# A change to a kernel

A Trainium2 kernel in raw Bass. Each change is traced through the code before it is run; then its result is given, and at the end why.

## The inputs

From the reference program:

~~~python
D_MODEL = 1024
BATCH = 1
SEQ = 256
DEPTH = 2
D_MIX = D_MODEL
CONV_W = D_MIX // 4
CONV_K = 31
POOL_W = D_MIX // 4
POOL_WINDOWS = (2, 4, 8, 16)
POOL_G = 4
POOL_GW = POOL_W // POOL_G
HEAD_DIM = 64
ATTN_W = D_MIX // 2
N_HEADS = ATTN_W // HEAD_DIM
IDX_HEADS = 4
IDX_DIM = 64
TOPK_MAX = 256
Q_BLOCK = 128
ROPE_THETA = 10000.0
PLE_DIM = 256
EPS = 1e-6
SPLITS = (CONV_W, CONV_W, CONV_W,
          POOL_W, POOL_W,
          ATTN_W, ATTN_W, ATTN_W, ATTN_W,
          IDX_HEADS * IDX_DIM, IDX_DIM, IDX_HEADS)
D_IN = 3 * CONV_W + 2 * POOL_W + 4 * ATTN_W + IDX_HEADS * IDX_DIM + IDX_DIM + IDX_HEADS
CTX_LEN = 256
GRID_W = 64
NEG_INF = -1e30
GLA_HEADS = 6
GLA_DK = 32
GLA_DV = 64
GLA_LOWRANK = 16
GLA_TAU = 16.0
GLA_CHUNK = 16
ROPE_BASE = 10000.0
SC_WIDTH = 256
SC_GROUPS = 4
NA_HEADS = 6
NA_DH = 64
NA_WIN_ROWS = 8
NA_WIN_COLS = 16
FFN_DIM = 2816
GLA_QK = GLA_HEADS * GLA_DK
GLA_V = GLA_HEADS * GLA_DV
NA_W = NA_HEADS * NA_DH
_drawn_inputs = setup_inputs
def setup_inputs(seed=0):
    out = dict(first_inputs(seed))
    for name, value in second_inputs(seed + 1).items():
        if name != "x":
            out[name + "_2"] = value
    return out
def setup_inputs(seed=0):
    import zlib
    import numpy as np
    out = dict(_drawn_inputs(seed))
    spreads = {}
    factors = {'conv_dw_b': 4.73,
     'conv_ln_b': 8.0,
     'conv_pw_b': 5.814,
     'pool_b': 6.271,
     'gla_wg2_fw_2': 2.916,
     'gla_bg_fw_2': 8.0,
     'gla_wg2_bw_2': 2.872,
     'gla_bg_bw_2': 8.0,
     'gla_norm_g_2': 6.386,
     'sc_conv_b_2': 8.0,
     'na_rpb_2': 64.0,
     'ffn_conv_b_2': 7.119,
     'norm_ffn_g_2': 2.962}
    for name, (base, spread) in spreads.items():
        noise = np.random.default_rng([zlib.crc32(name.encode()), seed]).standard_normal(out[name].shape)
        drawn = base * np.exp(spread * noise) if base else spread * noise
        out[name] = __import__('jax').numpy.asarray(drawn.astype(out[name].dtype))
    for name, factor in factors.items():
        out[name] = (out[name] * factor).astype(out[name].dtype)
    return out
~~~

## The kernel

This version passes the check below. Parts that the changes do not touch are left out, as marked.

~~~python
from contextlib import ExitStack
import numpy as np
import concourse.bass as bass
from concourse import mybir
F32 = mybir.dt.float32
F32R = mybir.dt.float32r
ALU = mybir.AluOpType
ACT = mybir.ActivationFunctionType
AX_X = mybir.AxisListType.X
P = 128
T = 256
TC = 512
TT = T // P
NTOK = TC // P
D = 1024
KS = D // P
DEPTH = 2
UNIT = 1024
EPS = 1e-6
CONV_W, CONV_K, POOL_W = 256, 31, 256
POOL_WINDOWS = (2, 4, 8, 16)
HD, NH1 = 64, 8
IDXH = 4
TOPK = T // 4
PLE = 256
TILES1 = ["kiwi"] + ["qi"] * 2 + ["val"] * 2 + ["glu"] * 2 + ["qa"] * 2 + ["ka"] * 2 + ["qb"] * 2 + ["kb"] * 2 + \
    ["pin"] * 2 + ["agate"] * 4 + ["cgate"] * 2 + ["pgate"] * 2
Z1 = {n: TILES1.index(n) for n in TILES1}
NZ1 = len(TILES1)
NATIVE_TILES = range(Z1["kb"], Z1["cgate"])
ATTEND_FROM = 14
ROPES1 = (("kiwi", 1), ("qi", 2), ("qa", 2), ("ka", 2), ("qb", 2), ("kb", 2))
ROTATE_AT = {2: 0, 3: 1, 9: 2, 11: 3, 13: 4, 15: 5}
INDEX_AT = 5
ROWS1 = (2, 4, 7, 10)
# ... lines 36 to 44 stand in the diff
ITEMS1 = [(pr, qt, P * (qt + 1)) for qt in range(TT) for pr in range(NH1 // 2)]
Y_ORDER = (4, 5, 6, 7, 2, 3, 0, 1)
GH, GDK, GDV = 6, 32, 64
NAH = 6
FFN = 2816
FT = FFN // P
CH = 32
NCH = P // CH
CAP = float(np.float32(np.exp(80.0)))
TILES2 = ["gqa", "gka", "gqk", "glr"] + ["scb"] * 2 + ["scc"] * 2 + ["scx"] * 2 + ["r"] * 3 + \
    ["nk"] * 3 + ["nq"] * 3
Z2 = {n: TILES2.index(n) for n in TILES2}
NZ2 = len(TILES2)
NFIRST = 4
LAT_ONLY = ("nq", "r", "scb", "scc", "scx")
VW = 384
def param_columns():
    cols, at = {}, 0
    def add(name, n):
        nonlocal at
        cols[name] = at
        at += n
    for l in range(DEPTH):
        for name, n in (("norm", KS), ("bin", NZ1), ("dww", 2 * CONV_K), ("dwb", 2), ("lng", 2), ("lnb", 2),
                        ("pwb", 2), ("poolb", 2), ("pools", 2), ("bv", 4)):
            add(f"{name}{l}", n)
    add("fin1", KS)
    for l in range(DEPTH):
        for name, n in (("nmix", KS), ("nffn", KS), ("bada", 48), ("glag", 1), ("scw", 6), ("scbias", 2),
                        ("fw", 3 * 2 * FT), ("fb", 2 * FT)):
            add(f"{name}{l}", n)
    add("fin2", KS)
    add("cvec", 2 * KS)
    return cols, at
PC, NPC = param_columns()
ROW_U = 4
ROW_TILES = 12
ROWS2 = (0, 2)
FIRST_OUT_AT = ({7: (0,), 8: (1,), 9: (2,), 10: (3,), 11: (4,)}, {6: (0, 1), 7: (2, 3), 8: (4,)})
DOT_TILES = range(5, 24)
DOTS_FIRST = 20
# ... lines 86 to 90 left out
def stream():
    widths, native, beside = [], [], []
    def add(ws, unsplit=False):
# ... lines 94 to 99 left out
    for l in range(DEPTH):
        add([UNIT] * 4)
        for t in range(NZ1):
            add([UNIT], t in NATIVE_TILES)
# ... lines 104 to 144 left out
def build(nc, ws, prm, crep, cc, c1, c2, xt, ptin, mat1, wgp, nab, out):
    with ExitStack() as ctx:
        sems = {}
        def S(name):
            if name not in sems:
                sems[name] = ctx.enter_context(nc.semaphore(name))
            return sems[name]
        def sb(stack, name, shape, dt=F32):
            return stack.enter_context(nc.sbuf_tensor(name, shape, dt))
        X = sb(ctx, "X", [P, KS, TC])
        NHI = sb(ctx, "NHI", [P, KS, TC], F32R)
        NLO = sb(ctx, "NLO", [P, KS, TC], F32R)
        RAWB = sb(ctx, "RAWB", [P, RAW, UNIT])
        WHI = sb(ctx, "WHI", [P, SPL, UNIT], F32R)
        WLO = sb(ctx, "WLO", [P, SPL, UNIT], F32R)
        CST = sb(ctx, "CST", [P, NCC])
        PRM = sb(ctx, "PRM", [P, NPC])
        MOD = sb(ctx, "MOD", [P, DEPTH, 48, 2])
        GM = sb(ctx, "GM", [P, KS, 2])
        CV2 = sb(ctx, "CV2", [P, KS, 40])
        ROWS = sb(ctx, "ROWS", [P, 512])
        GR = sb(ctx, "GR", [P, 4, 2 * TT])
        PICK = sb(ctx, "PICK", [P, 2 * NTOK - 1])
        def cst(name):
            a, n = CC[name]
            return CST[:, a:a + n]
        def prm_col(name, i=0, n=1):
            a = PC[name] + i
            return PRM[:, a:a + n]
        st = ExitStack()
        K1 = sb(st, "K1", [P, NC1])
        V1 = sb(st, "V1", [P, TT, 512])
        M1 = sb(st, "M1", [P, 768])
        PLEH = sb(st, "PLEH", [P, 2, 2, T], F32R)
        PIN = sb(st, "PIN", [P, 2, T])
        RT = sb(st, "RT", [P, 512])
        WI = sb(st, "WI", [P, TT, IDXH])
        RL = sb(st, "RL", [P, 2, T])
        SC = sb(st, "SC", [P, TT, T])
        MB = sb(st, "MB", [P, TT, T])
        M8 = sb(st, "M8", [P, 8])
        L1 = sb(st, "L1", [P, 3, 2, T])
        PT1 = sb(st, "PT1", [P, 2, 2, T])
        ST1 = sb(st, "ST1", [P, 3, 4, 2])
        OB = sb(st, "OB", [P, 4, T])
# ... lines 190 to 195 stand in the diff
        PL = sb(st, "PL", [P, KS, T])
        PB = sb(st, "PB", [P, 2])
        GT1 = sb(st, "GT1", [P, 8, T])
        SG = sb(st, "SG", [P, 2, T])
        Y1 = sb(st, "Y1", [P, KS, T])
        MS1 = sb(st, "MS1", [P, 4, T])
        PICK2 = sb(st, "PICK2", [P, KS, 6])
        RC = sb(st, "RC", [P, T])
        GF = sb(st, "GF", [P, KS])
        end = ExitStack()
        Z = sb(end, "Z", [P, NZ1, T])
        end.close()
        end = ExitStack()
        ZH = sb(end, "ZH", [P, KS, T], F32R)
        ZL = sb(end, "ZL", [P, KS, T], F32R)
        TBC = sb(end, "TBC", [P, KS, T])
        end.close()
        st.close()
        mix = ExitStack()
        K2 = sb(mix, "K2", [P, NC2])
        ZB = sb(mix, "ZB", [P, NZ2, TC])
        V2 = sb(mix, "V2", [P, 4, 2 * VW])
        AM = sb(mix, "AM", [P, TC])
        OM = sb(mix, "OM", [P, 3, TC])
        GS = sb(mix, "GS", [P, 4, 24])
        st = ExitStack()
        WG = sb(st, "WG", [64, 192])
        MR = sb(st, "MR", [P, 3, 21])
        EK = sb(st, "EK", [P, 4 * 1184])
        GQ = sb(st, "GQ", [P, 3072])
        BK = sb(st, "BK", [P, 3072])
        end = ExitStack()
        CREP1 = sb(end, "CREP1", [P, 2, D])
        DP1 = sb(end, "DP1", [P, D])
        end.close()
        EQ = sb(st, "EQ", [P, 3, TC])
        QX = sb(st, "QX", [P, 1024])
        EQ0 = sb(st, "EQ0", [P, 3, T])
        st.close()
        st = ExitStack()
# ... lines 236 to 242 left out
        st = ExitStack()
# ... lines 244 to 246 left out
        st = ExitStack()
# ... lines 248 to 305 left out
            def nth(self, name, k=1):
                self.seen[name] = self.seen.get(name, 0) + k
                return self.seen[name]
# ... lines 309 to 321 left out
        def _(sp):
            def load_x(k):
                sp.dma_start(X[:, 2 * k:2 * k + 2, 0:T], xt[:, 2 * k:2 * k + 2, 0:T]).then_inc(S(f"ld_x{k}"), 16)
            load_x(0)
            for u in range(NU):
                if u in (1, 2):
                    load_x(u + u - 1)
                    if u == 1:
                        load_x(2)
                if u >= RAW:
                    w = ORDER[u - RAW]
                    if w == DOT:
                        sp.wait_ge(S("dot_summed"), DOTTED[D_AT.index(u - RAW) + 1])
                    elif w == ROW:
                        sp.wait_ge(S("row_done"), R_AT.index(u - RAW) + 1)
                    elif NATIVE[w]:
                        sp.wait_ge(S("unit_done"), w + 1)
                    else:
                        sp.wait_ge(S("lo_ready"), SPLIT_NO[w] + 1)
                n = UNIT if ORDER[u] < 0 else WIDTHS[ORDER[u]]
                sp.dma_start(RAWB[:, u % RAW, 0:n], ws[u, :, 0:n]).then_inc(S(f"raw{u % RAW}"), 16)
            for k in range(0, KS, 2):
                sp.wait_ge(S("x_new"), KS * (DEPTH + 1) + k + 2)
                sp.dma_start(out[:, k:k + 2, :], X[:, k:k + 2, 0:T]).then_inc(S("stored"), 16)
            sp.wait_ge(S("stored"), 16 * KS // 2)
        @block.gpsimd
        def _(pool):
            me = Side(pool, "pool")
            nc.gpsimd.memset(CV2[:], 0.0).then_inc(S("cv_zeroed"), 1)
            pool.wait_ge(S("ld_x1"), 16)
            pool.dma_start(CST[:], cc).then_inc(S("ld_cst"), 16)
            pool.dma_start(PRM[:, KS:], prm[:, KS:]).then_inc(S("ld_prm"), 16)
            for l in range(DEPTH):
                if l > 0:
                    pool.wait_ge(S("x_new"), me.nth("x_new", KS))
                if l == 0:
                    pool.wait_ge(S("ms_ready"), 1)
                pool.dma_start(M1[:], mat1[l]).then_inc(S("ld_p1"), 16)
                pool.dma_start(PIN[:], ptin[l]).then_inc(S("ld_p1"), 16)
                if l == 0:
# ... lines 362 to 367 stand in the diff
                pool.wait_ge(S("z_freed"), NZ1 * (l + 1))
            me.seen["z_freed"] = NZ1 * DEPTH
            pool.wait_ge(S("x_split"), me.nth("x_split", KS * DEPTH))
            pool.wait_ge(S("s_freed"), me.nth("s_freed", 2 * len(ITEMS1) * DEPTH))
            pool.wait_ge(S("y_split"), me.nth("y_split", KS * DEPTH))
            for l in range(DEPTH):
                pool.wait_ge(S("x_split"), me.nth("x_split", KS))
                if l == 0:
                    pool.dma_start(CREP1[:], crep).then_inc(S("ld_crep"), 16)
                pool.dma_start(K2[:], c2).then_inc(S("ld_c2"), 16)
                pool.dma_start(WG[:], wgp[l]).then_inc(S("ld_c2"), 16)
                nt = 4 if l < DEPTH - 1 else 2
                nc.gpsimd.memset(keys(1, 1, nt)[:, :, 0:CH], -1.0e30)
                nc.gpsimd.memset(EK[:, 672 * nt:1184 * nt], -1.0e30)
                if l == 0:
                    pool.wait_ge(S("dot_summed"), DOTTED[DOTS_FIRST])
                nc.gpsimd.memset(QX[:, 512:1024], 0.0).then_inc(S("pads_set"), 1)
                pool.wait_ge(S("b_ready"), me.nth("b_ready", 3))
                nc.gpsimd.memset(GQ[:], 0.0).then_inc(S("pool_chain"), 1)
                pool.wait_ge(S("pool_chain"), me.nth("pool_chain"))
                pool.wait_ge(S("eq_ready"), me.nth("eq_ready"))
                for i in range(nt):
                    if i >= 2:
                        pool.wait_ge(S("a_ready"), me.nth("a_ready", 3))
                    for h in range(4):
                        r = slice(32 * h, 32 * h + 32)
                        q = QD[r, i % 2, :, :].rearrange("p j (c h t) -> p j c h t", c=NCH, h=4)[:, :, :, h, :]
                        ins = nc.gpsimd.tensor_copy(q, EQ[r, :, i * P:(i + 1) * P].rearrange("p j (c t) -> p j c t", c=NCH))
                    ins.then_inc(S("qd_ready"), 1)
                pool.wait_ge(S("a_ready"), me.nth("a_ready", 6))
                nc.gpsimd.memset(NB[:, :, :, :, T:], 0.0).then_inc(S("nb_zeroed"), 1)
                per_pair = 2 * TT * (2 if l < DEPTH - 1 else 1)
                for pr in range(NAH // 2):
                    if pr >= 2:
                        pool.wait_ge(S("s_freed"), me.nth("s_freed", per_pair))
                    for e in range(2):
                        pool.dma_start(NB[:, pr % 2, e, :, 0:T], nab[l, 2 * pr + e]).then_inc(S(f"ld_nb{pr % 2}"), 16)
                if l == 0:
                    pool.wait_ge(S("wo_freed"), KS * DEPTH + 1)
                    pool.dma_start(CREP2[:], crep).then_inc(S("ld_crep"), 16)
# ... lines 408 to 411 left out
        def _(pe):
# ... lines 413 to 657 left out
            for l in range(DEPTH):
# ... lines 659 to 670 left out
                def rotate(g):
                    name, k = ROPES1[g]
                    z, b = Z1[name], 4 + g // 5
# ... lines 674 to 676 left out
                    ins = nc.tensor.matmul(bank[b][:, 0:k * T], c1v("perm"),
                                           Z[:, z:z + k, :].rearrange("p a t -> p (a t)"), start=True, stop=True)
                    ins.then_inc(S("rot_ready"), 1)
                    read_by(b, "rot_freed")
                def head_weights():
                    pe.wait_ge(S("z_freed"), zb + Z1["kiwi"] + 1)
                    for qt in range(TT):
                        if 6 + qt in held:
                            pe.wait_ge(*held[6 + qt])
                        ins = nc.tensor.transpose(bank[6 + qt][:, 0:P], Z[:, Z1["kiwi"], qt * P:(qt + 1) * P], cst("ident"))
                        ins.then_inc(S("wi_ready"), 1)
                        read_by(6 + qt, "wi_freed")
                def index(i):
# ... lines 690 to 693 left out
                    ins = nc.tensor.matmul(bank[b][:, 0:nk], Z[half(h), Z1["qi"] + h // 2, qt * P:(qt + 1) * P],
                                           Z[half(h), Z1["kiwi"], 0:nk], start=True, stop=True)
                    ins.then_inc(S("idx_ready"), 1)
                    read_by(b, "idx_freed")
                def attend(k):
                    n = len(ITEMS1)
                    if k < n:
# ... lines 701 to 703 left out
                        q, c = (Z1["qa"], Z1["ka"])[0:2] if pr < 2 else (Z1["qb"], Z1["kb"])
# ... lines 705 to 707 left out
                        for e in range(2):
                            ins = nc.tensor.matmul(bank[2 + e][:, 0:nk], Z[half(e), q + pr % 2, qt * P:(qt + 1) * P],
                                                   Z[half(e), c + pr % 2, 0:nk], start=True, stop=True)
# ... lines 711 to 739 left out
                def pool_turn():
                    pe.wait_ge(S("z_freed"), zb + Z1["pin"] + 2)
                    if 5 in held:
                        pe.wait_ge(*held[5])
                    for t in range(TT):
                        for m in range(2):
                            ins = nc.tensor.transpose(bank[5][:, t * T + m * P:t * T + (m + 1) * P],
                                                      Z[:, Z1["pin"] + m, t * P:(t + 1) * P], cst("ident"))
# ... lines 748 to 768 left out
                def channel_mean(b, src, given, freed):
                    pe.wait_ge(S(given), me.nth(given))
                    if b in held:
                        pe.wait_ge(*held[b])
                    for k in range(2):
                        ins = nc.tensor.matmul(bank[b][:, 0:T], cst("ones256"), src[:, k, :], start=(k == 0), stop=(k == 1))
                    ins.then_inc(S("cstat_ready"), 1)
                    read_by(b, freed)
                def conv_mix():
                    pe.wait_ge(S("conv_silu"), me.nth("conv_silu"))
                    for m in range(2):
                        if 6 + m in held:
                            pe.wait_ge(*held[6 + m])
                        for k in range(2):
                            ins = nc.tensor.matmul(bank[6 + m][:, 0:T], M1[:, k * T + m * P:k * T + (m + 1) * P], CV[:, k, :],
# ... lines 784 to 788 left out
                    for j in range(4):
                        b = me.next_tile()
                        if b in held:
                            pe.wait_ge(*held[b])
                        for k in range(2):
                            w = slice((2 * j + k) * P, (2 * j + k + 1) * P)
                            nc.tensor.matmul(bank[b][:, 0:T], hi[:, w], PLEH[:, 0, k, :], start=(k == 0), stop=False)
                            nc.tensor.matmul(bank[b][:, 0:T], hi[:, w], PLEH[:, 1, k, :], start=False, stop=False)
                            ins = nc.tensor.matmul(bank[b][:, 0:T], lo[:, w], PLEH[:, 0, k, :], start=False, stop=(k == 1))
                        ins.then_inc(S("unit_done" if j == 3 else "ple_ready"), 1)
                        read_by(b, "ple_freed")
                for t in range(NZ1):
                    b = t % 4 if t < ATTEND_FROM - 1 else t % 2
                    if t < UNDIVIDED:
                        fm(KS, T, x_lat, "zr_ready", b=b)
                        made["z_freed"] = made.get("z_freed", 0) + 1
                    elif t in NATIVE_TILES:
                        native(b, "z_freed")
                    else:
                        fm(KS, T, x_new, "z_freed", "x_split" if t == UNDIVIDED else None, b=b)
                    if t in ROWS1:
                        i = ROWS1.index(t)
                        pe.wait_ge(S("c_ready"), 1)
                        rows(5, 4 * (i % 2), 4 * (i % 2) + 4, i // 2, 2)
                    if t == ROW_GROUP_AT:
                        columns(5, 2)
                    if t == 2:
                        pe.wait_ge(S("ld_c1"), 16)
                        head_weights()
                    if t in ROTATE_AT:
                        rotate(ROTATE_AT[t])
                    if t == INDEX_AT:
                        pe.wait_ge(S("qi_roped"), l + 1)
                        pe.wait_ge(S("ki_ready"), l + 1)
                    if INDEX_AT <= t < INDEX_AT + 4:
                        index(2 * (t - INDEX_AT))
                        index(2 * (t - INDEX_AT) + 1)
                    if l > 0 and t == CTX_SUMS_AT:
                        pe.wait_ge(S("csq_sum"), 2)
                        gathered_sums(PL, "csum_ready", "csum_eps")
                    if l > 0 and t == CTX_SUMS_AT + 2:
                        spread_scales("rc_tok", "rc_spread")
                        read_by(4, "rc_copied")
                    if t >= ATTEND_FROM:
                        attend(t - ATTEND_FROM)
                    if t == 17:
                        pool_turn()
                    if t == 19:
                        pool_means()
                    if t == 21:
                        pool_mix()
                    if t == 23:
                        channel_mean(4, CV, "conv_ready", "xc_ready")
                channel_mean(5, CT, "conv_sq", "cvar_eps")
                pe.wait_ge(S("ple_split"), l + 1)
                ple()
                ple()
                fm_side_by_side(2, T, x_lat, "wo_freed", "y_split", Y_ORDER, 6, conv_mix)
                for m in range(2, KS):
                    fm(KS, T, x_lat, "wo_freed")
                fm_side_by_side(2, T, x_mid, "gate_freed", "h_split")
                for m in range(2, KS):
                    fm(KS, T, x_mid, "gate_freed")
                    if l > 0 and m in (4, 6):
                        weighted_sums(m - 4)
            me.seen["z_freed"] = NZ1 * DEPTH
            me.seen["t_ready"] = KS * (DEPTH + 1)
            for l in range(DEPTH):
                uc = l < DEPTH - 1
                n, rhs = (TC, x_all) if uc else (T, x_lat)
                seqs = 2 if uc else 1
                if l == 0:
                    first_values()
                else:
                    spread_scales("r_tok", "r_spread", NTOK)
                    held[4] = (S("t_ready"), me.nth("t_ready", 2 * KS))
                    tm(4, VW, "x_split")
                def rotate(t):
                    b = 4 + t
                    if b in held:
                        pe.wait_ge(*held[b])
                    ins = nc.tensor.matmul(bank[b][:, 0:T], c2v("perm"), ZB[:, t, 0:T], start=True, stop=True)
                    ins.then_inc(S("rot_ready"), 1)
                    read_by(b, "rot_freed")
                def gates(i):
                    q, d, b = i // 2, i % 2, GATE_BANK[i]
                    if b in held:
                        pe.wait_ge(*held[b])
                    r = slice(32 * d, 32 * d + 17)
                    for t in range(2):
                        ins = nc.tensor.matmul(bank[b][:, t * 192:(t + 1) * 192],
                                               ZB[r, Z2["glr"], (2 * q + t) * P:(2 * q + t + 1) * P], WG[r, :],
                                               start=True, stop=True)
                    ins.then_inc(S("gate_ready"), 1)
                    read_by(b, "g_ready")
                def beside_values(u):
# ... lines 885 to 1116 left out
        def _(act):
# ... lines 1118 to 1184 left out
            def unscaled_hi(l, s):
                A(NHI[:, s, 0:T], X[:, s, 0:T], ACT.Identity, scale=prm_col(f"norm{l}", s)).then_inc(S("xh_ready"), 1)
            def split_hi(n, src, o, given, slabs=range(KS), first=0):
                for s in slabs:
                    act.wait_ge(S(given), me.nth(given))
                    A(NHI[:, first + s, o:o + n], src[:, s, 0:n]).then_inc(S("xh_ready"), 1)
# ... lines 1191 to 1219 left out
            for l in range(DEPTH):
# ... lines 1221 to 1272 left out
                def out(i):
                    for pr in (2 * i, 2 * i + 1):
                        ins = A(OB[:, pr, :], bank[6 + i][:, pr % 2 * T:(pr % 2 + 1) * T], ACT.Identity, bias=prm_col(f"bv{l}", pr))
                    ins.then_inc(S("o_freed"), 1)
                def silu(name, g0, n):
                    z = Z1[name]
                    act.wait_ge(S("z_freed"), zb + z + n)
                    for k in range(0, n, 2):
                        ins = A(GT1[:, g0 + k:g0 + k + 2, :], Z[:, z + k:z + k + 2, :], ACT.Silu)
# ... lines 1282 to 1284 left out
                for t in range(UNDIVIDED):
# ... lines 1286 to 1288 left out
                    A(Z[:, t, :], Z[:, t, :], ACT.Identity, bias=prm_col(f"bin{l}", t)).then_inc(S("z_freed"), 1)
                    if l == 0 and t == 1:
                        act.wait_ge(S("cv_zeroed"), 1)
                        A(CV2[:, :, 8:10], prm_col("cvec", 0, 2 * KS).rearrange("p (s c) -> p s c", c=2), ACT.Silu).then_inc(S("c_ready"), 1)
                    beside(t)
                for t in range(UNDIVIDED, NZ1):
                    if t == NZ1 - 1:
                        act.wait_ge(S("xc_ready"), me.nth("xc_ready"))
                        A(CT[:], CV[:], ACT.Square).then_inc(S("conv_sq"), 1)
                        split_to(me.u + 2 + AHEAD)
                    unit()
                    A(Z[:, t, :], bank[t % 4 if t < ATTEND_FROM - 1 else t % 2][:, 0:T], ACT.Identity,
                      bias=prm_col(f"bin{l}", t)).then_inc(S("z_freed"), 1)
                    if t == 6:
                        act.wait_ge(S("z_freed"), zb + Z1["glu"] + 2)
                        A(SG[:], Z[:, Z1["glu"]:Z1["glu"] + 2, :], ACT.Sigmoid).then_inc(S("glu_ready"), 1)
# ... lines 1305 to 1309 left out
                    if t == 3:
                        act.wait_ge(S("ki_roped"), l + 1)
                        A(Z[64:P, Z1["kiwi"], :], Z[0:64, Z1["kiwi"], :]).then_inc(S("ki_ready"), 1)
# ... lines 1313 to 1335 left out
                    if t == 22:
                        act.wait_ge(S("pw_ready"), me.nth("pw_ready"))
                        act.wait_ge(S("pb_ready"), l + 1)
                        for m in range(2):
                            ins = A(YP[:, m, :], bank[5][:, m * T:(m + 1) * T], ACT.Identity, bias=PB[:, m:m + 1],
                                    scale=prm_col(f"pools{l}", m))
                        ins.then_inc(S("yp_ready"), 1)
                    if t == 22:
                        act.wait_ge(S("pv_done"), 8 * l + 6)
                        out(0)
                        silu("agate", 4, 4)
                    if t == 23:
                        act.wait_ge(S("pv_done"), 8 * l + 8)
                        out(1)
                        silu("cgate", 0, 2)
# ... lines 1351 to 1368 left out
                for k in range(2):
                    ins = A(CV[:, k, :], CV[:, k, :], ACT.Silu, bias=prm_col(f"lnb{l}", k), scale=prm_col(f"lng{l}", k))
                ins.then_inc(S("conv_silu"), 1)
                for m in range(2):
                    act.wait_ge(S("pw_ready"), me.nth("pw_ready"))
                    A(CT[:, m, :], bank[6 + m][:, 0:T], ACT.Identity, bias=prm_col(f"pwb{l}", m)).then_inc(S("pw_freed"), 1)
# ... lines 1375 to 1383 left out
                for m in range(KS + 2):
# ... lines 1385 to 1388 left out
                    if m < KS:
                        A(SG[:, m % 2, :], bank[me.next_tile()][:, 0:T], ACT.Sigmoid).then_inc(S("gate_freed"), 1)
# ... lines 1391 to 1403 left out
            for l in range(DEPTH):
# ... lines 1405 to 1554 left out
                for p in range(FT + 2):
                    if p < FT:
                        for w in range(2):
# ... lines 1558 to 1561 left out
                            A(CF[:, w, p % 3, 0:n], bank[me.next_tile()][:, 0:n], ACT.Identity,
                              bias=prm_col(f"fb{l}", j), scale=prm_col(f"fw{l}", 2 * FT + j)).then_inc(S("centre_ready"), 1)
# ... lines 1564 to 1576 left out
        def _(dve):
# ... lines 1578 to 1600 left out
                    V.scalar_tensor_tensor(t, m, -0.5, g, ALU.mult, ALU.mult).then_inc(S("dve_chain"), 1)
                    dve.wait_ge(S("dve_chain"), me.nth("dve_chain"))
                    V.tensor_tensor(t, t, g, ALU.mult).then_inc(S("dve_chain"), 1)
# ... lines 1604 to 1627 left out
            def divide(l, t):
                dve.wait_ge(S("unit_done"), (4 + NZ1 + 2 + 2 * KS) * l + 4 + t + 1)
                V.tensor_tensor(Z[:, t, :], bank[t][:, 0:T], MS1[:, 3, :], ALU.mult).then_inc(S("zr_ready"), 1)
            def unscaled_lo(l, s):
                dve.wait_ge(S("xh_ready"), me.nth("xh_ready"))
                V.scalar_tensor_tensor(NLO[:, s, 0:T], X[:, s, 0:T], prm_col(f"norm{l}", s), NHI[:, s, 0:T].bitcast(F32),
                                       ALU.mult, ALU.subtract).then_inc(S("u_split"), 1)
            def split_lo(n, src, o, done, slabs=range(KS)):
                for s in slabs:
                    dve.wait_ge(S("xh_ready"), me.nth("xh_ready"))
                    V.tensor_tensor(NLO[:, s, o:o + n], src[:, s, 0:n], NHI[:, s, o:o + n].bitcast(F32), ALU.subtract).then_inc(S(done), 1)
            def modulation(b, tiles=1):
# ... lines 1640 to 1642 left out
                for i in range(tiles):
                    at = slice(first + 4 * i, first + 4 * i + 4)
                    made = bank[b][:, 0:8 * tiles].rearrange("p (j r c) -> p j r c", j=4, c=2)[:, :, i, :]
                    ins = V.tensor_tensor(MOD[:, l, at, :], made, bl(prm_col(f"bada{l}", at.start, 4), 2), ALU.add)
                ins.then_inc(S("mod_done"), 1)
            taken = [0]
            def dot():
# ... lines 1650 to 1656 left out
                for c in range(DOT_N[k]):
                    if k > 0 or c > 0:
                        dve.wait_ge(S("dot_summed"), me.nth("dot_summed"))
                    V.tensor_tensor_reduce(out=prod[:], in0=RAWB[:, u % RAW, :], in1=rep[:, c, :], scale=1.0,
                                                 scalar=prm_col(f"bada{l}", at), op0=ALU.mult, op1=ALU.add,
# ... lines 1662 to 1693 left out
            V.memset(UP[:, :, 0:CONV_K - 1], 0.0).then_inc(S("dve_chain"), 1)
            dve.wait_ge(S("dve_chain"), me.nth("dve_chain"))
            for l in range(DEPTH):
# ... lines 1697 to 1710 left out
                for s in range(KS + 1):
# ... lines 1712 to 1715 left out
                    if s < KS:
                        V.scalar_tensor_tensor(Y1[:, s, :], X[:, s, 0:T], prm_col(f"norm{l}", s), MS1[:, 3, :],
# ... lines 1718 to 1725 left out
                if l == 0:
                    dve.wait_ge(S("ld_prm"), 16)
                    V.scalar_tensor_tensor(PICK2[:, :, 3], prm_col("fin1", 0, KS), 1.0 / D, prm_col("fin1", 0, KS),
# ... lines 1729 to 1731 left out
                def rope(g, done):
                    name, k = ROPES1[g]
                    r = slice(0, P if k == 2 else 64)
                    z = Z[r, Z1[name]:Z1[name] + k, :]
                    rt = RT[r, 0:k * T].rearrange("p (a t) -> p a t", a=k)
                    dve.wait_ge(S("rot_ready"), me.nth("rot_ready"))
                    V.tensor_tensor(rt, bank[4 + g // 5][r, 0:k * T].rearrange("p (a t) -> p a t", a=k),
                                    bc(c1v("sin")[r, :], k), ALU.mult).then_inc(S("rot_freed"), 1)
                    V.tensor_tensor(z, z, bc(c1v("cos")[r, :], k), ALU.mult).then_inc(S("dve_chain"), 1)
                    dve.wait_ge(S("rot_freed"), me.nth("rot_freed"))
                    dve.wait_ge(S("dve_chain"), me.nth("dve_chain"))
                    V.tensor_tensor(z, z, rt, ALU.add).then_inc(S(done), 1)
                    dve.wait_ge(S(done), me.nth(done))
                def index(i):
                    qt, h = i // IDXH, i % IDXH
                    nk = P * (qt + 1)
                    dve.wait_ge(S("idx_freed"), me.nth("idx_freed"))
                    if h == 0:
                        ins = V.tensor_scalar(SC[:, qt, 0:nk], RL[:, i % 2, 0:nk], WI[:, qt, h:h + 1], None, ALU.mult)
                    else:
                        ins = V.scalar_tensor_tensor(SC[:, qt, 0:nk], RL[:, i % 2, 0:nk], WI[:, qt, h:h + 1],
                                                     SC[:, qt, 0:nk], ALU.mult, ALU.add)
                    ins.then_inc(S("rl_used"), 1)
                    dve.wait_ge(S("rl_used"), me.nth("rl_used"))
                def topk(qt, r0, r1):
                    nk = P * (qt + 1)
                    sc, causal = SC[:, qt, 0:nk], c1v("causal")[:, qt * T:qt * T + nk]
                    if r0 == 0:
                        V.tensor_tensor(sc, sc, causal, ALU.add).then_inc(S("dve_chain"), 1)
                        dve.wait_ge(S("dve_chain"), me.nth("dve_chain"))
                    for _ in range(r0, r1):
                        V.max(M8[:], sc).then_inc(S("dve_chain"), 1)
                        dve.wait_ge(S("dve_chain"), me.nth("dve_chain"))
                        V.match_replace(out=sc, in_to_replace=M8[:], in_values=sc, imm_value=-3.0e38).then_inc(S("dve_chain"), 1)
                        dve.wait_ge(S("dve_chain"), me.nth("dve_chain"))
                    if r1 == TOPK // 8:
                        V.tensor_scalar(MB[:, qt, 0:nk], sc, -2.0e38, -1.0e30, ALU.is_gt, ALU.mult).then_inc(S("dve_chain"), 1)
                        dve.wait_ge(S("dve_chain"), me.nth("dve_chain"))
                        V.tensor_tensor(MB[:, qt, 0:nk], MB[:, qt, 0:nk], causal, ALU.add).then_inc(S("dve_chain"), 1)
                        dve.wait_ge(S("dve_chain"), me.nth("dve_chain"))
                def taps(k0, k1):
                    for k in range(k0, k1):
                        for m in range(2):
                            w, src = prm_col(f"dww{l}", m * CONV_K + k), UP[:, m, k:k + T]
                            if k == 0:
# ... lines 1777 to 1788 stand in the diff
                def attend(k):
                    n = len(ITEMS1)
                    if k < n:
                        s, (pr, qt, nk) = k % 3, ITEMS1[k]
                        if k >= 3:
                            dve.wait_ge(S("pt_ready"), me.nth("pt_ready"))
                        dve.wait_ge(S("s_ready"), me.nth("s_ready"))
                        for e in range(2):
                            V.tensor_tensor_reduce(out=L1[:, s, e, 0:nk], in0=bank[2 + e][:, 0:nk], in1=MB[:, qt, 0:nk],
                                                   scale=1.0, scalar=-3.0e38, op0=ALU.add, op1=ALU.max,
                                                   accum_out=ST1[:, s, 0, e:e + 1]).then_inc(S("s_freed"), 1)
                        dve.wait_ge(S("s_freed"), me.nth("s_freed", 2))
                        V.tensor_scalar(ST1[:, s, 1, :], ST1[:, s, 0, :], -HD ** -0.5, None, ALU.mult).then_inc(S("l_ready"), 1)
                        if k in TAPS_BESIDE:
                            taps(*TAPS_BESIDE[k])
                        if k == 1:
                            rope(5, "qk_roped")
                        dve.wait_ge(S("e_ready"), me.nth("e_ready", 2))
                        V.reciprocal(ST1[:, s, 3, :], ST1[:, s, 2, :]).then_inc(S("r_ready"), 1)
                    elif k in TAPS_BESIDE:
                        taps(*TAPS_BESIDE[k])
                    if k in TOPK1_AFTER:
# ... lines 1811 to 1816 stand in the diff
                        V.tensor_tensor(CV[:], CV[:], bc(bank[4][:, 0:T], 2), ALU.subtract).then_inc(S("xc_ready"), 1)
                        dve.wait_ge(S("xc_ready"), me.nth("xc_ready"))
                        dve.wait_ge(S("silu_ready"), 3 * l + 1)
                        dve.wait_ge(S("o_freed"), me.nth("o_freed", 2))
                        gated(OB, range(4), 4, 4)
                    if t == 2:
                        divide(l, 2)
                    if t > 0:
                        rest()
                    if t == ROW_GROUP_AT + 1:
                        modulation(5, 2)
                    if l > 0 and t == CTX_SUMS_AT - 1:
                        dve.wait_ge(S("csq_ready"), KS // 2)
                        for n in (4, 2):
                            V.tensor_tensor(PL[:, 0:n, :], PL[:, 0:n, :], PL[:, n:2 * n, :], ALU.add).then_inc(S("csq_sum"), 1)
                            dve.wait_ge(S("csq_sum"), me.nth("csq_sum"))
                    if l > 0 and t == CTX_SUMS_AT + 1:
                        dve.wait_ge(S("csum_ready"), 1)
                        V.tensor_scalar(GR[:, 0, 0:TT], bank[4][:, 0:TT], EPS, None, ALU.add).then_inc(S("csum_eps"), 1)
                    if l > 0 and t == CTX_SUMS_AT + 2:
                        rsqrt(*(GR[:, i, 0:TT] for i in (0, 2, 1, 3)), "rc_tok")
# ... lines 1838 to 1845 stand in the diff
                    if t == 4:
                        dve.wait_ge(S("z_freed"), zb + Z1["qi"] + 2)
                        rope(1, "qi_roped")
                    if t == 5:
                        dve.wait_ge(S("wi_freed"), TT * (l + 1))
                    if t == 9:
                        dve.wait_ge(S("ple_hi"), l + 1)
                        V.tensor_tensor(PLEH[:, 1, :, :], PIN[:], PLEH[:, 0, :, :].bitcast(F32), ALU.subtract).then_inc(S("ple_split"), 1)
                    if INDEX_AT < t <= INDEX_AT + 4:
                        index(2 * (t - INDEX_AT) - 2)
                        index(2 * (t - INDEX_AT) - 1)
                    if t in (10, 12, 14):
                        g = t // 2 - 3
                        dve.wait_ge(S("z_freed"), zb + Z1[ROPES1[g][0]] + 2)
                        rope(g, "qk_roped")
                    if t in TOPK0_AT:
                        topk(0, *TOPK0_AT[t])
                    if t in TOPK1_AT:
                        topk(1, *TOPK1_AT[t])
                    if t == 14:
                        dve.wait_ge(S("z_freed"), zb + Z1["kb"] + 2)
                    if t in TAPS_AT:
                        taps(*TAPS_AT[t])
                    if t >= ATTEND_FROM:
                        attend(t - ATTEND_FROM)
                me.nth("pt_ready", 3)
                me.seen["z_freed"] = zb + NZ1
                def lows(src, slabs, first):
                    for m in slabs:
                        dve.wait_ge(S("xh_ready"), me.nth("xh_ready"))
                        V.tensor_tensor(NLO[:, first + m, 0:T], src[:, m, :], NHI[:, first + m, 0:T].bitcast(F32),
                                        ALU.subtract).then_inc(S("y_split"), 1)
                split_to(me.u + 1 + AHEAD)
                dve.wait_ge(S("cstat_ready"), me.nth("cstat_ready"))
                V.tensor_scalar(MS1[:, 0, :], bank[5][:, 0:T], EPS, None, ALU.add).then_inc(S("cvar_eps"), 1)
                lows(OB, range(4), 4)
                rsqrt(MS1[:, 0, :], MS1[:, 2, :], MS1[:, 1, :], MS1[:, 3, :])
                rest(2)
                V.tensor_tensor(CV[:], CV[:], bc(MS1[:, 3, :], 2), ALU.mult).then_inc(S("cn_ready"), 1)
                dve.wait_ge(S("silu_ready"), 3 * l + 3)
# ... lines 1886 to 1892 left out
                if l > 0:
                    V.scalar_tensor_tensor(GM[:], MOD[:, 0, SC1:SC1 + KS, :], 1.0, bl(prm_col("nmix0", 0, KS), 2),
                                           ALU.add, ALU.mult).then_inc(S("dve_chain"), 1)
                    dve.wait_ge(S("dve_chain"), me.nth("dve_chain"))
                    V.tensor_tensor(GF[:], GM[:, :, 0], prm_col("fin1", 0, KS), ALU.mult).then_inc(S("gf_made"), 1)
# ... lines 1898 to 1914 left out
                for m in range(KS):
                    rest()
                    dve.wait_ge(S("gate_freed"), me.nth("gate_freed"))
                    V.tensor_tensor(PL[:, m, :], PL[:, m, :], SG[:, m % 2, :], ALU.mult).then_inc(S("dve_chain"), 1)
# ... lines 1919 to 1937 left out
            V.tensor_scalar(GR[:, 0, TT:], sums[:, :, 0], EPS, None, ALU.add).then_inc(S("dve_chain"), 1)
# ... lines 1939 to 1955 left out
            for s in range(KS):
                V.scalar_tensor_tensor(X[:, s, 0:T], X[:, s, 0:T], prm_col("fin1", s), bank[4][:, T:TC],
                                       ALU.mult, ALU.mult).then_inc(S("x_new"), 1)
            def modulate(l, n, gain, shift, scale, rests=()):
                seqs = n // T
                V.scalar_tensor_tensor(GM[:, :, 0:seqs], MOD[:, l, scale:scale + KS, 0:seqs], 1.0, bl(prm_col(gain, 0, KS), seqs),
# ... lines 1962 to 2001 left out
            for l in range(DEPTH):
# ... lines 2003 to 2020 left out
                def short_conv(k):
                    a, x = ZB[:, Z2["scc"] + k, 0:n], ZB[:, Z2["scx"] + k, 0:n]
                    V.tensor_tensor(a, a, x, ALU.mult).then_inc(S("dve_chain"), 1)
                    dve.wait_ge(S("dve_chain"), me.nth("dve_chain"))
                    w = [prm_col(f"scw{l}", 2 * tap + k) for tap in range(3)]
                    V.tensor_scalar(x, a, w[1], prm_col(f"scbias{l}", k), ALU.mult, ALU.add).then_inc(S("dve_chain"), 1)
                    dve.wait_ge(S("dve_chain"), me.nth("dve_chain"))
                    a, y = seq(a, n), seq(x, n)
                    V.scalar_tensor_tensor(y[:, :, 1:], a[:, :, :-1], w[0], y[:, :, 1:], ALU.mult, ALU.add).then_inc(S("dve_chain"), 1)
                    dve.wait_ge(S("dve_chain"), me.nth("dve_chain"))
                    V.scalar_tensor_tensor(y[:, :, :-1], a[:, :, 1:], w[2], y[:, :, :-1], ALU.mult, ALU.add).then_inc(S("dve_chain"), 1)
# ... lines 2032 to 2080 left out
                def key_products(j):
                    dve.wait_ge(S("ex_ready"), me.nth("ex_ready"))
                    for js, d, r in SETS:
                        if js != j:
                            continue
                        src = K45[r, 0:n] if j == 2 else ZB[r, Z2["gka"], 0:n]
                        for c in range(NCH):
# ... lines 2088 to 2090 left out
                            ins = V.scalar_tensor_tensor(o, o, CAP, src.rearrange("p (i t) -> p i t", t=P)[:, :, k], ALU.min, ALU.mult)
# ... lines 2092 to 2127 left out
                def output(k):
                    z = ZB[:, Z2["r"] + k, 0:n]
                    dve.wait_ge(S("osq_ready"), me.nth("osq_ready"))
                    V.scalar_tensor_tensor(z, bank[O_BANK[k]][:, 0:n], prm_col(f"glag{l}"), z,
# ... lines 2132 to 2232 left out
                for p in range(FT + 2):
                    if p < FT:
                        for w in range(2):
# ... lines 2236 to 2243 left out
                            V.scalar_tensor_tensor(y[:, :, 1:], b[:, :, :-1], prm_col(f"fw{l}", j),
                                                   y[:, :, 1:], ALU.mult, ALU.add).then_inc(S("dve_chain"), 1)
                            dve.wait_ge(S("dve_chain"), me.nth("dve_chain"))
                            V.scalar_tensor_tensor(y[:, :, :-1], b[:, :, 1:], prm_col(f"fw{l}", 4 * FT + j),
# ... lines 2248 to 2265 left out
            for s in range(KS):
                V.scalar_tensor_tensor(X[:, s, 0:T], X[:, s, 0:T], prm_col("fin2", s), bank[4][:, 0:T],
# ... lines 2268 to 2278 left out
def columns1():
    o = np.cumsum([0, 256, 256, 256, 256, 256, 512, 512, 512, 512, 256, 64, 4])
    val, glu, cg, pin, pg, q, k, v, ag, qi, ki, wi = o[:12]
    base = {"qa": q, "ka": k, "qb": q + 2 * P, "kb": k + 2 * P, "qi": qi, "val": val, "glu": glu, "cgate": cg, "pin": pin,
            "pgate": pg, "agate": ag}
    out = []
    for t, name in enumerate(TILES1):
        if name == "kiwi":
            out.append(np.concatenate([ki + np.arange(64), wi + np.arange(4), np.full(60, -1)]))
        else:
            out.append(base[name] + (t - Z1[name]) * P + np.arange(P))
# ... lines 2290 to 2366 left out
def kernel(**inp):
# ... lines 2368 to 2421 left out
    for l in range(DEPTH):
# ... lines 2423 to 2425 left out
        prm[:, PC[f"dww{l}"]:PC[f"dww{l}"] + 62] = a["conv_dw_w"][l].reshape(CONV_K, 2, P).transpose(2, 1, 0).reshape(P, 62)
        for name, src in (("dwb", "conv_dw_b"), ("lng", "conv_ln_g"), ("lnb", "conv_ln_b"), ("pwb", "conv_pw_b"),
# ... lines 2428 to 2430 left out
            par(f"{name}{l}", a[src][l])
# ... lines 2432 to 2462 left out
~~~

## The check

Each version is built for the chip and then run in the instruction-level simulator with its race detector on. The run must end, and the outputs must be finite and agree with the reference within bounds. A version can fail by a data race, a semaphore race, a deadlock, NaN or inf, wrong values, a read of memory that it has not written, or a refusal by the build. The simulator fills memory that was never written with NaN and refuses most reads of bytes that still belong to an earlier tile.

## Change 1, to the kernel above

~~~diff
--- before.py
+++ after.py
@@ -36,9 +36,10 @@
 ROW_GROUP_AT = 12
 CTX_SUMS_AT = 6
 UNDIVIDED = 3
+POOL_TAPS = range(21, CONV_K)
 TAPS_AT = {10: (0, 1)}
-TAPS_BESIDE = {0: (1, 2), 2: (3, 4), 3: (7, 8), 4: (11, 12), 5: (15, 16), 6: (19, 20), 7: (23, 24), 8: (27, 28)}
-TAPS_AFTER = {1: (2, 3), 2: (4, 7), 3: (8, 11), 4: (12, 15), 5: (16, 19), 6: (20, 23), 7: (24, 27), 8: (28, CONV_K)}
+TAPS_BESIDE = {0: (1, 2), 2: (3, 4), 3: (6, 7), 4: (9, 10), 5: (12, 13), 6: (15, 16), 7: (18, 19)}
+TAPS_AFTER = {1: (2, 3), 2: (4, 6), 3: (7, 9), 4: (10, 12), 5: (13, 15), 6: (16, 18), 7: (19, 21)}
 TOPK0_AT = {8: (0, 1), 9: (1, 4), 10: (4, 6), 11: (6, 8)}
 TOPK1_AT = {12: (0, 1), 13: (1, 3), 14: (3, 5)}
 TOPK1_AFTER = {0: (5, 7), 1: (7, 8)}
@@ -190,6 +191,7 @@
         UP = sb(st, "UP", [P, 2, CONV_K - 1 + T])
         CV = sb(st, "CV", [P, 2, T])
         CT = sb(st, "CT", [P, 2, T])
+        CP = sb(st, "CP", [P, 2, T])
         PD = sb(st, "PD", [P, 2, T])
         UT = sb(st, "UT", [P, TT, 2 * P])
         YP = sb(st, "YP", [P, 2, T])
@@ -362,6 +364,19 @@
                     pool.dma_start(K1[:], c1).then_inc(S("ld_c1"), 16)
                     pool.wait_ge(S("ld_prm"), 16)
                 nc.gpsimd.tensor_tensor(PB[:], prm_col(f"poolb{l}", 0, 2), prm_col(f"pools{l}", 0, 2), ALU.mult).then_inc(S("pb_ready"), 1)
+                pool.wait_ge(S("up_made"), l + 1)
+                for k in POOL_TAPS:
+                    for m in range(2):
+                        w, src = prm_col(f"dww{l}", m * CONV_K + k), UP[:, m, k:k + T]
+                        if k == POOL_TAPS[0]:
+                            ins = nc.gpsimd.tensor_scalar(CP[:, m, :], src, w, None, ALU.mult)
+                        else:
+                            ins = nc.gpsimd.scalar_tensor_tensor(CP[:, m, :], src, w, CP[:, m, :], ALU.mult, ALU.add)
+                    if k < POOL_TAPS[-1]:
+                        ins.then_inc(S("pool_chain"), 1)
+                        pool.wait_ge(S("pool_chain"), me.nth("pool_chain"))
+                    else:
+                        ins.then_inc(S("pool_taps"), 1)
                 pool.wait_ge(S("z_freed"), NZ1 * l + 18)
                 if l == 0:
                     pool.dma_start(X[:, :, T:TC], xt[:, :, T:TC]).then_inc(S("ld_ctx"), 16)
@@ -1777,12 +1792,12 @@
                                 ins = V.tensor_scalar(CV[:, m, :], src, w, prm_col(f"dwb{l}", m), ALU.mult, ALU.add)
                             else:
                                 ins = V.scalar_tensor_tensor(CV[:, m, :], src, w, CV[:, m, :], ALU.mult, ALU.add)
-                        if k < CONV_K - 1:
-                            ins.then_inc(S("dve_chain"), 1)
-                            dve.wait_ge(S("dve_chain"), me.nth("dve_chain"))
-                        else:
-                            ins.then_inc(S("conv_ready"), 1)
-                            dve.wait_ge(S("conv_ready"), me.nth("conv_ready"))
+                        ins.then_inc(S("dve_chain"), 1)
+                        dve.wait_ge(S("dve_chain"), me.nth("dve_chain"))
+                def add_pool_taps():
+                    dve.wait_ge(S("pool_taps"), l + 1)
+                    V.tensor_tensor(CV[:], CV[:], CP[:], ALU.add).then_inc(S("conv_ready"), 1)
+                    dve.wait_ge(S("conv_ready"), me.nth("conv_ready"))
                 def gated(src, slabs, g0, first):
                     for m in slabs:
                         V.tensor_tensor(src[:, m, :], src[:, m, :], GT1[:, g0 + m, :], ALU.mult).then_inc(S("y_ready"), 1)
@@ -1811,6 +1826,8 @@
                         topk(1, *TOPK1_AFTER[k])
                     if k in TAPS_AFTER:
                         taps(*TAPS_AFTER[k])
+                    if k == n:
+                        add_pool_taps()
                 for t in range(NZ1):
                     if t == NZ1 - 1:
                         dve.wait_ge(S("cstat_ready"), me.nth("cstat_ready"))
@@ -1838,8 +1855,8 @@
                     if t == 7:
                         dve.wait_ge(S("glu_ready"), l + 1)
                         dve.wait_ge(S("z_freed"), zb + Z1["val"] + 2)
-                        V.tensor_tensor(UP[:, :, CONV_K - 1:], Z[:, Z1["val"]:Z1["val"] + 2, :], SG[:], ALU.mult).then_inc(S("dve_chain"), 1)
-                        dve.wait_ge(S("dve_chain"), me.nth("dve_chain"))
+                        V.tensor_tensor(UP[:, :, CONV_K - 1:], Z[:, Z1["val"]:Z1["val"] + 2, :], SG[:], ALU.mult).then_inc(S("up_made"), 1)
+                        dve.wait_ge(S("up_made"), l + 1)
                     if t == 2:
                         dve.wait_ge(S("z_freed"), zb + Z1["kiwi"] + 1)
                         rope(0, "ki_roped")
~~~

### Trace

1. The diff, hunk by hunk.
- Constants: `POOL_TAPS = range(21, CONV_K)` is added; `TAPS_BESIDE` and `TAPS_AFTER` lose key 8 and are redistributed.
- Allocation: `CP`, [P, 2, 256] fp32, 2048 B per partition, sits between `CT` and `PD`.
- GpSimd: per layer, wait `up_made`, then 10 taps x 2 halves from `UP` and `PRM` into `CP`; increments `pool_chain` and `pool_taps`.
- DVE `taps`: always increments `dve_chain`; `add_pool_taps` adds `CP` to `CV` and increments `conv_ready`.
- DVE `attend`: calls `add_pool_taps` at `k == n`.
- DVE t == 7: the `UP` product increments `up_made` in place of `dve_chain`.

2. Is every tap applied exactly once? `TAPS_AT[10]` gives 0. Key 0 beside gives 1; key 1 after gives 2; key 2 gives 3, then 4-5; key 3 gives 6, then 7-8; key 4 gives 9, then 10-11; key 5 gives 12, then 13-14; key 6 gives 15, then 16-17; key 7 gives 18, then 19-20. GpSimd covers 21 to 30. All 31 taps occur once, and the bias enters only at k = 0 on DVE. The first GpSimd tap is a plain multiply, so `CP` is written before it is read as an accumulator.

3. When does the addition run? `ITEMS1` has 2 x 4 = 8 entries, so n = 8. `attend(t - ATTEND_FROM)` runs for t = 14 to 24, giving k = 0 to 10, so k == 8 occurs once per layer, at t = 22. The old final tap also completed at k = 8. PE calls `channel_mean(4, CV, "conv_ready", ...)` at t = 23. `conv_ready` therefore still counts one per layer, and DVE's own `me.nth("conv_ready")` asks for 1, then 2. DVE itself subtracts the mean at t = 24, after its own wait. Tap 20 ends with a `dve_chain` wait, so `CV` has landed before the addition.

4. Does GpSimd read `UP` complete? The product writes columns 30 to 285 and increments `up_made` to l+1. Columns 0 to 29 come from the memset before the layer loop, whose `dve_chain` wait DVE passes first. The `up_made` increment follows that wait, so `pool.wait_ge(S("up_made"), l + 1)` covers both parts. For k = 30, the source is columns 30 to 285 of 286, in bounds. `w` lies in the `dww` columns: layer 0 has `norm` 8 and `bin` 25 first, so `dww0` starts at 33, inside `prm[:, KS:]`. GpSimd waits for `ld_prm` 16 in layer 0 before this. The bytes are present.

5. Do the accumulations on GpSimd race with each other? At k = 21, m = 0 then m = 1; only m = 1 increments `pool_chain`. At k = 22, m = 0 reads and rewrites the `CP[:, 0, :]` that the unmarked instruction wrote. The Trainium skill says the GpSimd queue is strict FIFO per Q7, while consecutive Pool instructions are no barrier between cores. Here every instruction covers the same 128 partitions, so each core reads only its own earlier output, and an all-core completion of m = 1 follows each core's m = 0. The wait for `pool_chain` then stands between taps. Taps 21 to 29 give nine increments in layer 0; the waits ask for 1 to 9. Tap 30 gives `pool_taps`. DVE needs both halves: the second half's increment completes after the first on each core, and the wait is for l+1.

6. Does the extra use of `pool_chain` disturb the later use? In layer 1 values go 10 to 18. The later loop's GQ memset raises it to 19 and waits `me.nth("pool_chain")`, which gives 19, because `seen` was advanced at each tap. All printed increments of `pool_chain` come from GpSimd, so no other engine can satisfy these waits.

7. Are `UP` and `CP` reused safely across layers? In layer 1 DVE rewrites `UP` at t = 7. Before that DVE passed `pool_taps` >= 1 at t = 22 of layer 0, after the last GpSimd read. GpSimd rewrites `CP` only after `up_made` >= 2, which DVE raises after the layer 0 addition; the addition was followed by `dve.wait_ge(S("conv_ready"), ...)`. Both reuse orders hold.

8. Could the new wait close a cycle? GpSimd now blocks until DVE t = 7. That point needs `glu_ready` and `z_freed`, from ACT at t up to 6. What follows the taps on GpSimd is the wait for `NZ1 * l + 18` and, in layer 0, the context load, which already came after tile 17. The M1, PIN and K1 loads and `PB` are issued before the taps. DVE's wait at t = 22 needs only GpSimd taps, which need no later DVE work. The context load may be late but nothing in the taps depends on it. No cycle appears.

9. Does removing the `dve_chain` increment at t = 7 lose an order? The replacement `dve.wait_ge(S("up_made"), l + 1)` holds DVE until the product lands, and the sole printed producer adds one per layer. The DVE counters use `me.nth`, so they shrink consistently.

10. Does 2048 B fit, and does the shifted layout matter? Phase 1 after the common buffers: K1 through OB is about 40,600 B if K1 has only the printed perm, sin, cos and causal; UP through GF about 44,500; Z 25,600: roughly 110,700, or 112,760 with `CP`. Phase 2's list has ZB 38,912, V2 12,288, EK 18,944, GQ and BK 24,576, EQ, QX, EQ0 13,312 and smaller ones, 117,628 B plus K2. K1's true width is left out, but on printed fields phase 2 remains the larger, so the peak need not grow. The tail of phase 1 shifts upward under phase 2 buffers; GpSimd's phase 2 loads still wait for `x_split`, `s_freed` and `y_split`, and the printed phase 2 split follows the DVE end of phase 1. `CP` itself is last read long before this.

11. Are the new operands legal on GpSimd? All are SBUF fp32 starting at partition 0, with a [P, 1] pointer scalar; none is in PSUM. `tensor_scalar` and `scalar_tensor_tensor` on GpSimd are not otherwise used in the printed lines, which show `tensor_tensor`, `memset` and `tensor_copy`. The Trainium skill does not say whether the build takes the two new forms there. Sharing the SBUF port with DVE only blocks one engine for a time. This remains the unsettled point.

12. Do the values stay near the reference? The sum is split 21 + 10 in fp32, so only rounding order moves; the accumulator is fp32 throughout.

13. Forecast: counts, coverage and reuse all close. The riskiest access is DVE's read of `CP`, closed by `dve.wait_ge(S("pool_taps"), l + 1)`. The remaining doubt is a build refusal of the new GpSimd instruction, unsupported by any printed line. The version should pass.

Verdict before the run: it passes the check (chance of passing: 66 in 100).

### Result

The version was refused by the build.

~~~text
ValueError: I-869: Engine Pool is invalid for TensorScalarPtr instruction. Must be DVE. A scalar_tensor_tensor runs only on the Vector engine (DVE), and the compiler refuses the program. Use nc.vector.scalar_tensor_tensor
  line 2476, in kernel: build(nc, out=out, **aps)
  line 349, in build: @block.gpsimd
  line 374, in _: ins = nc.gpsimd.scalar_tensor_tensor(CP[:, m, :], src, w, CP[:, m, :], ALU.mult, ALU.add)
~~~

## Trying a fix

Step 11 left open whether GpSimd takes the two new forms; the build settles one of them. I-869 refuses `nc.gpsimd.scalar_tensor_tensor` at line 374, the change's fused tap for k = 22 to 30. The `tensor_scalar` taps for k = 21 were issued before it without an error. A repair that keeps these taps on GpSimd has to multiply and add in separate instructions, with a product buffer and a wait or an explicit drain between them. `tensor_tensor` on GpSimd already makes `PB`. Moving the taps back to DVE would undo the change. Allocating the buffer after `Z` in the same `end` stack moves no other tile. The other printed `scalar_tensor_tensor` calls are on DVE.

~~~diff
--- before.py
+++ after.py
@@ -207,4 +207,5 @@
         end = ExitStack()
         Z = sb(end, "Z", [P, NZ1, T])
+        CQ = sb(end, "CQ", [P, 2, T])
         end.close()
         end = ExitStack()
@@ -372,5 +373,9 @@
                             ins = nc.gpsimd.tensor_scalar(CP[:, m, :], src, w, None, ALU.mult)
                         else:
-                            ins = nc.gpsimd.scalar_tensor_tensor(CP[:, m, :], src, w, CP[:, m, :], ALU.mult, ALU.add)
+                            ins = nc.gpsimd.tensor_scalar(CQ[:, m, :], src, w, None, ALU.mult)
+                    if k > POOL_TAPS[0]:
+                        ins.then_inc(S("pool_chain"), 1)
+                        pool.wait_ge(S("pool_chain"), me.nth("pool_chain"))
+                        ins = nc.gpsimd.tensor_tensor(CP[:], CP[:], CQ[:], ALU.add)
                     if k < POOL_TAPS[-1]:
                         ins.then_inc(S("pool_chain"), 1)
~~~

Each product lands in `CQ` before the addition reads it, and the wait after the addition guards the next overwrite. `pool_chain` rises by 18 per layer, and `me.nth` follows each rise; tap 30's addition raises `pool_taps`. `CQ` costs 2048 B, bringing printed phase 1 to about 114,800 B, below phase 2's 117,628 B plus K2. A later refusal of `tensor_scalar`, or a race from the shift that `CP` itself caused, remains possible but less likely. Chance of passing: 80 in 100.

The patched version passed the check.

The pass confirms that the build takes `tensor_scalar` and `tensor_tensor` on GpSimd and that the sums agree; the patched version was not run on a chip. The patch cures the fault for the check. It gives up the fused step: taps 22 to 30 each need two multiplications, an addition and one more wait, and `CQ` takes 2048 B. That placing `CQ` beside `Z` was needed is not proven. Line 374 held the only printed `scalar_tensor_tensor` issued on GpSimd. The size comparison in the try takes a width for `K1` that the printed lines do not give; the build accepted the allocation.

## Why change 1 failed

The deciding rule is that a `scalar_tensor_tensor` runs only on the Vector engine. It comes from the build's message. Before the change these taps were issued as `V.scalar_tensor_tensor` inside the DVE program, so the rule was kept. No semaphore, shape or value takes part in the refusal.

On a chip. The build refuses this version, so no program exists and nothing reaches a chip.

The trace in hindsight. Step 11 met the place and did not settle it. It checked memory, dtype and start partition, then left engine legality open. Step 13 kept the refusal as the remaining doubt, called it "unsupported by any printed line" and still forecast a pass. The lack of a known refusal was counted as permission.

The printed code gave a warning. Each `scalar_tensor_tensor` printed before the change is issued as `V.scalar_tensor_tensor`, and the printed compute on GpSimd is only `memset`, `tensor_copy` and `tensor_tensor`. Step 11 recorded the second half of this. The pattern proves nothing alone, but it made the new call the largest risk. Step 13 named as the riskiest access the DVE read of `CP`, which its own wait closes.

Of the two forms doubted, `tensor_scalar` was accepted in the patched version. The tap coverage in step 2 and the timing of the addition in step 3 hold.

To carry over. When a change moves work to another engine, check each instruction kind against what that engine may run before checking its order: a `scalar_tensor_tensor` runs only on VectorE, while the build accepted these `tensor_scalar` and `tensor_tensor` calls on GpSimd.
